# A change to a kernel

A Trainium2 kernel in raw Bass. Each change is traced through the code before it is run; then its result is given, and at the end why.

## The inputs

From the reference program:

~~~python
D_MODEL = 2048
BATCH = 1
SEQ = 256
DEPTH = 1
N_MEM = 256
NORM_EPS = 1e-6
SSD_WIDTH = D_MODEL // 2
SSD_HEAD_DIM = 64
SSD_HEADS = SSD_WIDTH // SSD_HEAD_DIM
SSD_GROUPS = 2
SSD_HEADS_PER_GROUP = SSD_HEADS // SSD_GROUPS
SSD_STATE = 128
SSD_CONV = 4
SSD_CHUNK = 128
SSD_CONV_DIM = SSD_WIDTH + 2 * SSD_GROUPS * SSD_STATE
SSD_IN = SSD_WIDTH + SSD_CONV_DIM + SSD_HEADS
RWKV_WIDTH = D_MODEL - SSD_WIDTH
RWKV_HEAD_DIM = 64
RWKV_HEADS = RWKV_WIDTH // RWKV_HEAD_DIM
RWKV_DECAY_RANK = 96
RWKV_AAA_RANK = 96
RWKV_GATE_RANK = 256
RWKV_IN = 3 * RWKV_WIDTH + RWKV_DECAY_RANK + RWKV_AAA_RANK + RWKV_GATE_RANK
RWKV_LN_EPS = 64e-5
MIX_WIDTH = SSD_WIDTH + RWKV_WIDTH
D_IN = SSD_IN + RWKV_IN
XATTN_HEADS = 4
XATTN_HEAD_DIM = D_MODEL // XATTN_HEADS
D_FF = 4 * D_MODEL
GRID_W = 64
CTX_LEN = 256
D_MIX = D_MODEL
HEAD_DIM = 128
NA_WIDTH = D_MIX // 2
NA_HEADS = NA_WIDTH // HEAD_DIM
NA_KH = 8
NA_KW = 16
FN_WIDTH = D_MIX // 4
FN_GROUPS = 4
HY_ORDER = 2
HY_BANDS = 16
def setup_inputs(seed=0):
    out = dict(first_inputs(seed))
    for name, value in second_inputs(seed + 1).items():
        if name != "x":
            out[name + "_2"] = value
    return out
def setup_inputs(seed=0):
    import zlib
    import numpy as np
    out = dict(_drawn_inputs(seed))
    spreads = {}
    factors = {'norm_mix_g': 2.709,
     'ssd_conv_b': 6.753,
     'ssd_norm_g': 4.999,
     'rwkv_w2': 7.308,
     'rwkv_a0': 4.184,
     'rwkv_k_k': 4.581,
     'rwkv_k_a': 3.123,
     'rwkv_ln_w': 8.0,
     'rwkv_ln_b': 8.0,
     'norm_x_g': 8.0,
     'norm_mem_g': 8.0,
     'norm_ffn_g': 3.398,
     'final_norm_g': 2.852,
     'norm1_g_2': 8.0,
     'norm2_g_2': 21.844,
     'na_rpb_2': 64.0,
     'hy_conv_b_2': 40.078,
     'hy_b1_2': 7.274,
     'hy_b2_2': 8.0,
     'hy_freq_2': 8.0,
     'hy_bias_2': 8.0,
     'mix_norm_g_2': 35.392,
     'ffn_conv_b_2': 24.304,
     'final_norm_g_2': 20.679}
    for name, (base, spread) in spreads.items():
        noise = np.random.default_rng([zlib.crc32(name.encode()), seed]).standard_normal(out[name].shape)
        drawn = base * np.exp(spread * noise) if base else spread * noise
        out[name] = jnp.asarray(drawn.astype(out[name].dtype))
    for name, factor in factors.items():
        out[name] = (out[name] * factor).astype(out[name].dtype)
    return out
~~~

## The kernel

This version passes the check below. Parts that the changes do not touch are left out, as marked.

~~~python
from contextlib import ExitStack
from itertools import accumulate, islice
import concourse.bass as bass
from concourse import mybir
F32 = mybir.dt.float32
F32R = mybir.dt.float32r
ACT = mybir.ActivationFunctionType
ALU = mybir.AluOpType
AX_X = mybir.AxisListType.X
ADD, SUB, MUL, MAX, MIN = ALU.add, ALU.subtract, ALU.mult, ALU.max, ALU.min
P = 128
T = 256
# ... lines 13 to 35 left out
MATS = ["ident", "ones", "bones"]
MATS1 = ["cm", "l1", "t1", "t2", "t4", "t8", "t16", "t32", "strict", "incl"]
def offsets(items):
    out, at = {}, 0
# ... lines 40 to 46 left out
    def up(self, *points):
        self.n += self.by
        for point in points:
            self.points[point] = self.n
        return self.sem, self.by
    def at(self, *point):
        return self.sem, self.points.get(point[0] if len(point) == 1 else point, self.by)
    def now(self):
        return self.sem, self.n
# ... lines 56 to 110 left out
    for _ in range(n):
# ... lines 112 to 116 left out
    for _ in range(n):
# ... lines 118 to 133 left out
def bc(ap, axis, shape):
    return ap.unsqueeze(axis).to_broadcast(shape)
def build(nc, A_, out):
    top = ExitStack()
    with top:
# ... lines 139 to 144 left out
        def scope(side="left"):
            st = ExitStack()
            return st, lambda name, shape, dt=F32: st.enter_context(nc.sbuf_tensor(name, shape, dt, side=side))
        base, new = scope()
        PSUM = top.enter_context(nc.psum_tensor("psum", [P, 8, 512], F32))
# ... lines 150 to 156 left out
        MT = new("mats", [P, len(MATS) * P])
# ... lines 158 to 161 left out
        ident, ones, bones = (MT[:, i * P:(i + 1) * P] for i in range(3))
# ... lines 163 to 242 left out
        XT = new("xt", [P, 16, T])
# ... lines 244 to 301 left out
        TMA = new("tma", [P, 8, T])
        ACA = new("acca", [P, T])
        SQA = new("sqa", [P, 2, T])
        RSA = new("rsa", [P, 2, T])
# ... lines 306 to 314 left out
        def col(name, j=0, rows=P):
            return PK[0:rows, off[name] + j:off[name] + j + 1]
# ... lines 317 to 323 left out
        res, xat, ctx, ff1, sn = (Stage(count, n) for n in ("res", "xattn", "ctx", "ffn1", "norm2"))
# ... lines 325 to 329 left out
        d_xt, d_kx, d_cx, d_ms, d_df, d_fc, d_sp, d_out = (landing(n) for n in ("xt", "kx", "cx", "ms", "df", "fc", "sp", "out"))
# ... lines 331 to 367 left out
        PL = {}
# ... lines 369 to 397 left out
        def view(t, i):
            _, m, n = chunks[i]
# ... lines 400 to 402 left out
        def final(name):
# ... lines 404 to 410 left out
        def product_done(e, name):
            e.wait_ge(*mm.at("chunk", final(name)))
# ... lines 413 to 457 left out
        def gemm_p(e, blocks, pairs, need, starts=None, carry=None):
            for bi, (g, c0, n, ids) in enumerate(blocks):
                at = starts(n) if starts else [128 * j for j in range(n // 128)]
                for ci, (i, k0, m) in enumerate(ids):
# ... lines 462 to 468 left out
                    for j, s in enumerate(at):
                        for r, (XH, XL) in enumerate(pairs):
                            q = j * len(pairs) + r
                            o = tile_of(g, q)
                            for kk in range(m):
                                k = k0 + kk
                                last = i == ids[-1][0] and kk == m - 1
                                e.matmul(o, w_hi[:, kk, s:s + 128], XH[:, k, :], start=k == 0 and q % 2 == 0, stop=False,
                                         skip_group_check=True)
# ... lines 478 to 518 left out
        def gemm_tok_p(e, blocks, lhs, need):
            for bi, (g, c0, n, ids) in enumerate(blocks):
                for i, k0, m in ids:
# ... lines 522 to 527 left out
                    for r, (XH, XL, sl) in enumerate(lhs):
                        o = tok_tile(g, r, n)
                        for kk in range(m):
                            k = k0 + kk
                            last = i == ids[-1][0] and kk == m - 1
                            e.matmul(o, XH[:, k, sl], w_hi[:, kk, 0:n], start=k == 0 and r * n % 512 == 0, stop=False,
                                     skip_group_check=True)
# ... lines 535 to 557 left out
        def ada_first_a(e):
            for g in range(4):
                e.dma_start(X0[:, 4 * g:4 * g + 4, :], A_["x"][:, 4 * g:4 * g + 4, :]).then_inc(*d_x0[g].up("all"))
            e.dma_start(MT[:, :], A_["mats"]).then_inc(*d_mt.up("all"))
# ... lines 562 to 565 left out
        def ada_first_v(e):
            e.wait_ge(*d_mt.at("all"))
            e.reduce_max(CB[:, :], ident.rearrange("p (c r) -> p r c", r=32)[:, 0:2, :], AX_X).then_inc(*ada.v.up("comb"))
# ... lines 569 to 610 left out
        def modulation_v(e, n):
            e.wait_ge(*ada.p.at("mod", n))
            e.tensor_tensor(MOD[:, 4 * n:4 * n + 4, :], PSUM[:, ada_bank(n), 0:8].rearrange("p (n c) -> p n c", c=2),
                            bc(cols_of("ada_b", 4 * n, 4), 2, [P, 4, 2]), ADD).then_inc(*ada.v.up(("mod", n)))
# ... lines 615 to 622 left out
        def rows_v(e, n, ci, ids):
# ... lines 624 to 636 left out
            if ci == 7:
                e.wait_ge(*ada.v.now())
                e.tensor_tensor(a[:, 0, :], a[:, 0, :], a[:, 1, :], ADD).then_inc(*ada.v.up(("acc", n)))
# ... lines 640 to 651 left out
        def gather_p(e, n, acc):
            e.wait_ge(*ada.v.at("acc", n))
# ... lines 654 to 656 left out
        def mod_p(e, name, acc, weight=None):
# ... lines 658 to 666 left out
        def norm_a(e, s, src, tmp, rs, n_eps, H, gain=None, shift=None, need=None):
# ... lines 668 to 677 left out
            e.wait_ge(*s.p.at("ss"))
            e.activation(rs, PSUM[:, 4, 0:T], ACT.Sqrt, bias=col("eps6"), scale=1.0 / 2048).then_inc(*s.a.up("rt"))
            yield
            yield from normed_a(e, s, tmp, H, gain, shift)
        def normed_a(e, s, tmp, H, gain, shift):
            for g in range(4):
# ... lines 684 to 687 left out
                e.wait_ge(*s.v.at("scaled", g))
# ... lines 689 to 712 left out
        def norm_p(e, s, tmp, need=None):
# ... lines 714 to 722 left out
            x.then_inc(*s.p.up("ss"))
# ... lines 724 to 730 left out
        def norm_v(e, s, src, tmp, rs, H, L, gain, shift, free=None, gains=None):
# ... lines 732 to 737 left out
            e.wait_ge(*s.a.at("rt"))
            e.reciprocal(rs, rs).then_inc(*s.v.up("rs"))
# ... lines 740 to 744 left out
        def normed_v(e, s, src, tmp, rs, H, L, gain, shift):
# ... lines 746 to 749 left out
            for g in range(4):
# ... lines 751 to 758 left out
                x.then_inc(*s.v.up(("scaled", g)))
# ... lines 760 to 766 left out
        def sums_a(e, s, src, tmp, rs, rc=None, weight=None):
# ... lines 768 to 775 left out
            e.wait_ge(*s.p.at("ss"))
# ... lines 777 to 779 left out
            x.then_inc(*s.a.up("rt"))
# ... lines 781 to 787 left out
        def sums_p(e, s, tmp, column=False, weight=None):
# ... lines 789 to 796 left out
            x.then_inc(*s.p.up("ss"))
            yield weight
        def sums_v(e, s, rs, rc=None, weight=None):
            yield from idle(7, weight)
            e.wait_ge(*s.a.at("rt"))
# ... lines 802 to 804 left out
            x.then_inc(*s.v.up("rs"))
# ... lines 806 to 842 left out
        def spectrum_p(e):
            d = [HD[:, i, :] for i in range(3)]
            yield
            for layer, (wt, rhs) in enumerate(((FW1, ZT[:, :]), (FW2, d[2]))):
                if layer == 0:
                    e.wait_ge(*d_h1.at("all"))
                    e.wait_ge(*fn.a.at("rt"))
# ... lines 850 to 927 left out
        def ssd_evac_v(e, g, q, t, what):
            e.wait_ge(*mm.at("tile", g, q))
            if t == 0:
                e.wait_ge(*fn.v.at("rs"))
# ... lines 932 to 949 left out
        def ssd_v(e):
# ... lines 951 to 983 left out
            for c in range(2):
# ... lines 985 to 987 left out
                e.tensor_tensor(XD[:, c, :].rearrange("p (h d) -> p h d", d=64),
                                PSUM[:, 4 + 2 * c:6 + 2 * c, :].rearrange("p b (h d) -> p (b h) d", d=64),
                                bc(DTT[:, c, :], 2, [P, 16, 64]), MUL).then_inc(*ssd.v.up(("xd", c)))
                yield
            for c in range(2):
# ... lines 993 to 998 left out
                for b in range(4, 8):
                    h4 = slice(4 * b - 16, 4 * b - 12)
                    e.tensor_tensor(E[:, h4, :], csb[:, h4, :], bc(CST[:, c, h4], 2, [P, 4, P]), SUB).then_inc(*ssd.v.up(("seg", c, b)))
# ... lines 1002 to 1010 left out
                if c == 0:
                    e.wait_ge(*ssd.a.at("de"))
                    e.tensor_tensor(XE.rearrange("p (h d) -> p h d", d=64), XD[:, 0, :].rearrange("p (h d) -> p h d", d=64),
                                    bc(DE[:, 0, :], 2, [P, 16, 64]), MUL).then_inc(*ssd.v.up("xe"))
# ... lines 1015 to 1039 left out
            for g in range(2):
                yield
                e.wait_ge(*ssd.a.at("rg", g))
                e.reciprocal(RGS[:, g, :], RGS[:, g, :]).then_inc(*ssd.v.up())
# ... lines 1044 to 1050 left out
        def ssd_a(e):
            for n, j in enumerate(CONV):
                e.wait_ge(*ssd.v.at("conv", n))
                e.activation(XB[:, j, 3:T + 3], AC[:, j % 2, :], ACT.Silu, bias=col("conv_b", j)).then_inc(*ssd.a.up(("xs", n)))
# ... lines 1055 to 1058 left out
            e.activation(d[1], d[1], ACT.Exp, scale=-1.0).then_inc(*ssd.a.up())
            yield
            e.wait_ge(*ssd.a.now())
            e.activation(d[1], d[1], ACT.Ln, bias=col("one", rows=16)).then_inc(*ssd.a.up("ln"))
# ... lines 1063 to 1104 left out
            for g in range(2):
                e.wait_ge(*ssd.p.at("ss", g))
                e.activation(RGS[:, g, :], PSUM[:, 4 + g, 0:T], ACT.Sqrt, bias=col("eps6"), scale=1.0 / 512).then_inc(*ssd.a.up(("rg", g)))
# ... lines 1108 to 1113 left out
        def ssd_p(e):
# ... lines 1115 to 1189 left out
            for g in range(2):
# ... lines 1191 to 1193 left out
                x.then_inc(*ssd.p.up(("ss", g)))
# ... lines 1195 to 1234 left out
        def mixing_g(e):
            e.tensor_tensor(M1C[:, 1:10, 0:64], M1C[:, 1:10, 0:64], M1C[:, 1:10, 64:128], ADD).then_inc(*rw.g.up())
            e.tensor_tensor(M1C[:, 0, 0:64], ident[:, 0:64], ident[:, 64:128], ADD).then_inc(*rw.g.up("masks"))
# ... lines 1238 to 1242 left out
        def half_g(e, hf):
# ... lines 1244 to 1255 left out
            e.wait_ge(*rw.v.at("rt", hf))
# ... lines 1257 to 1281 left out
            if hf:
                e.wait_ge(*rw.p.at("s3", 1))
                e.dma_start(XT[:, :, :], A_["x"]).then_inc(*d_xt.up("all"))
            yield f"half{hf}"
        def pair_g(e, hf, tq):
# ... lines 1287 to 1301 left out
            e.tensor_tensor(EP[:, tq, :].rearrange("p (j c) -> p j c", c=64), bc(mask["eye"], 1, [P, 4, 64]),
                            bc(PCE[:, :, 1 + tq], 2, [P, 4, 64]), MUL).then_inc(*rw.g.up(("ep", *t.key)))
# ... lines 1304 to 1315 left out
        def half_v(e, hf):
# ... lines 1317 to 1336 left out
            e.wait_ge(*rw.a.at("rt", hf))
# ... lines 1338 to 1342 left out
            e.reciprocal(RN[:, 0, :], RN[:, 0, :]).then_inc(*rw.v.up(("rn", hf)))
            e.wait_ge(*rw.v.at("pce", hf))
            e.tensor_tensor(RT[:, :, :], RT[:, :, :], rr, MUL).then_inc(*rw.v.up(("rt", hf)))
# ... lines 1346 to 1375 left out
            e.reciprocal(IC[:, 0, :], IC[:, 0, :]).then_inc(*rw.v.up(("sd", hf)))
# ... lines 1377 to 1389 left out
        def pair_v(e, hf, tq):
# ... lines 1391 to 1405 left out
            e.tensor_tensor(by24(t.XT), both_banks(tq, 1), m24("t1"), MUL).then_inc(*rw.v.up())
            e.tensor_tensor(by24(t.MK), both_banks(tq, 0), m24("incl"), MUL).then_inc(*rw.v.up(("mk", *t.key)))
            e.wait_ge(rw.v.sem, rw.v.n - 1)
            e.tensor_tensor(by8(t.XT), by8(t.XT), m8("eye"), ADD).then_inc(*rw.v.up(("xt", *t.key, 1)))
            yield 0.5
            for s in LEVELS:
# ... lines 1412 to 1414 left out
                e.tensor_tensor(t.XT, t.XT, PSUM[:, t.b0, :], ADD).then_inc(*rw.v.up(("xt", *t.key, s)))
# ... lines 1416 to 1433 left out
        def half_a(e, hf):
# ... lines 1435 to 1462 left out
            e.activation(RT[:, :, :], CC[:, :, :], ACT.Exp).then_inc(*rw.a.up(("rt", hf)))
            e.activation(CC[:, :, :], CC[:, :, :], ACT.Exp, scale=-1.0).then_inc(*rw.a.up(("ec", hf)))
            yield 0.5
            e.wait_ge(*rw.p.at("n2", hf))
            e.activation(RN[:, 0, :], PSUM[:, 4, 0:T], ACT.Sqrt).then_inc(*rw.a.up(("rn", hf)))
# ... lines 1468 to 1484 left out
            e.activation(IC[:, 0, :], PSUM[:, 6, 0:T], ACT.Sqrt, bias=col("eps64"), scale=1.0 / 64).then_inc(*rw.a.up(("sd", hf)))
# ... lines 1486 to 1529 left out
        def to_heads(e, bank, src, what):
            for half in range(2):
                if half:
                    e.wait_ge(*rw.p.at(what, "left"))
                for j in (half, 2 + half):
                    r = slice(32 * j, 32 * j + 32)
                    for q in range(2):
                        at = 32 * j + 16 * q
                        x = e.matmul(PSUM[64 * q:64 * q + 64, bank + j // 2, T * half:T * half + T], ident[r, at:at + 1].to_broadcast([32, 64]),
# ... lines 1539 to 1625 left out
        def pair_p(e, hf, tq):
# ... lines 1627 to 1630 left out
            def turned(b, src, name, swapped=False):
                for j in range(4):
                    if swapped and j % 2:
                        for c in range(2):
                            ts = slice(128 * tq + 64 * c, 128 * tq + 64 * c + 64)
                            x = e.matmul(PSUM[64 - 64 * c:128 - 64 * c, b, 128 * j:128 * j + 128], src[:, j, ts], ident, start=True,
                                         stop=True)
                    else:
                        x = e.transpose(PSUM[:, b, 128 * j:128 * j + 128], src[:, j, tsl], ident)
# ... lines 1640 to 1650 left out
            def one(b, h, c, left, left_at, right, right_at, at, rows, out):
# ... lines 1652 to 1654 left out
            def by_parity(half, left, left_at, right, right_at, rows, out):
                for i in range(4):
                    for b, j in ((0, i // 2 * 2), (1, i // 2 * 2 + 1)):
                        q = i % 2
                        for c in range(2):
                            x = one(b0 + b, 2 * j + q, c, left, left_at, right, right_at, T * half + 128 * q + 64 * (j // 2), rows, out)
                return x
            def step_xt(h):
                for c in range(2):
                    x = one(b0, h, c, t.Z, slot, t.XT, slot, slot(h), 1, 1)
                return x
            def step_x(h):
                for c in range(2):
                    x = one(b1, h, c, t.XT, slot, t.Z, slot, slot(h), 1, 0)
                return x
            def outer(half, terms, chunks_of):
                for n, (left, left_at, right, right_at) in enumerate(terms):
                    for h in range(8):
                        q, j = h % 2, h // 2
                        for c in chunks_of:
                            x = e.matmul(PSUM[64 * q:64 * q + 64, b0 + c, T * half + 64 * j:T * half + 64 * j + 64],
                                         cell(left, c, left_at(h)), cell(right, c, right_at(h)), stop=n == len(terms) - 1,
                                         start=len(terms) == 1 or half == 0 and n == 0 and j == 0, skip_group_check=True)
# ... lines 1678 to 1734 left out
            by_parity(0, t.XT, slot, t.A, natural, 1, 0)
            by_parity(1, t.XT, slot, t.LV, slot, 1, 0).then_inc(*rw.p.up(("qw", *key)))
# ... lines 1737 to 1755 left out
        def xv_evac_a(e, g, r, bi, n, what):
# ... lines 1757 to 1759 left out
            e.activation(stage(u), tok_tile(g, r, n), ACT.Copy, scale=RC2[:, 2 * r:2 * r + 1]).then_inc(*ev_a.up((what, g)))
# ... lines 1761 to 1772 left out
        def add_v(e, name, g, q, t, what, scale=None):
            e.wait_ge(*mm.at("tile", g, q))
            for n, half in enumerate((second_of(g, q), first_of(g, q))):
                if n:
                    e.wait_ge(*ev_v.now())
                if scale is None:
                    x = e.tensor_tensor(XT[:, t, :], half, XT[:, t, :], ADD)
                else:
                    x = e.scalar_tensor_tensor(XT[:, t, :], half, scale(t), XT[:, t, :], MUL, ADD)
                x.then_inc(*(ev_v.up((what, g), ("x", name, t)) if n else ev_v.up()))
        def first_part_v(e, g, q, t, what):
            e.wait_ge(*mm.at("tile", g, q))
            e.scalar_tensor_tensor(XT[:, t, :], tile_of(g, q), MOD[:, 32 + t, 0:1], XT[:, t, :], MUL, ADD).then_inc(*ev_v.up((what, g)))
        def squares_a(e, name, t, acc, sq, key, gain=None):
            e.wait_ge(*ev_v.at("x", name, t))
            if t > 2:
                e.wait_ge(*res.g.at(key, name, t - 2))
            e.activation(acc if t == 0 else sq[:, t % 2, :], XT[:, t, :], ACT.Square,
                         scale=1.0 if gain is None else gain(t)).then_inc(*res.a.up((key, name, t)))
        def squares_g(e, name, t, acc, sq, key):
            if t:
                e.wait_ge(*res.a.at(key, name, t))
                if t > 1:
                    e.wait_ge(*res.g.at(key, name, t - 1))
                e.tensor_tensor(acc, acc, sq[:, t % 2, :], ADD).then_inc(*res.g.up((key, name, t)))
        def operand_a(e, name, t, gain):
            e.activation(GH[:, t, :], XT[:, t, :], ACT.Copy, scale=col(gain, t)).then_inc(*res.a.up(("hi", name, t)))
        def operand_v(e, name, t, gain):
            e.wait_ge(*res.a.at("hi", name, t))
            e.scalar_tensor_tensor(GL[:, t, :], XT[:, t, :], col(gain, t), GH[:, t, :].bitcast(F32), MUL,
                                   SUB).then_inc(*res.v.up(("lo", name, t)))
        def next_a(e, name, t, gain):
            squares_a(e, name, t, ACC[:, :], SQ2, "acc")
            operand_a(e, name, t, gain)
# ... lines 1807 to 1819 stand in the diff
        def factor_v(e, name, rs):
            e.wait_ge(*res.a.at("rt", name))
            e.reciprocal(rs, rs).then_inc(*res.v.up(("rs", name)))
        def xhead_p(e, hd):
            for st in range(2):
                u = 2 * hd + st
                e.wait_ge(*ev_v.at("q", 4 * hd + 3))
                if u == 0:
                    e.wait_ge(*d_kx.at("all"))
                    e.wait_ge(*res.a.at("rt", "out"))
# ... lines 1830 to 1836 left out
            for st in range(2):
# ... lines 1838 to 1840 left out
                for m in range(2):
                    x = e.transpose(PSUM[:, 4 + st, 128 * m:128 * m + 128], p[:, 128 * m:128 * m + 128], ident)
# ... lines 1843 to 1853 left out
        def xhead_v(e, hd):
# ... lines 1855 to 1862 left out
            for st in range(2):
# ... lines 1864 to 1866 left out
                e.reciprocal(s[:, 3:4], s[:, 2:3]).then_inc(*xat.v.up())
# ... lines 1868 to 1876 left out
        def xhead_a(e, hd):
            if hd == 0:
                product_done(e, "out")
            for st in range(2):
# ... lines 1881 to 1885 left out
                e.activation(TM[:, u % 4, :], PSUM[:, 4 + st, 0:T], ACT.Exp, bias=s[:, 1:2], scale=XSC,
# ... lines 1887 to 1901 left out
        def q_evac_v(e, g, q, t, what):
            e.wait_ge(*ev_a.at("q", t))
            e.tensor_tensor(QT[:, t, :], first_of(g, q), QT[:, t, :], ADD).then_inc(*ev_v.up((what, g)))
            if t == 0:
                e.wait_ge(*res.v.at("rs", "out"))
# ... lines 1907 to 1911 left out
        def up_evac_v(e, i, g, q, t, what):
# ... lines 1913 to 1915 left out
            if i == 0 and t == 0:
                e.wait_ge(*res.v.at("rs", "xo"))
            e.wait_ge(*ev_v.now())
            e.scalar_tensor_tensor(r, r, 0.0, RS[:, 0, :], MAX, MUL).then_inc(*ev_v.up(("up", i, t)))
# ... lines 1920 to 1939 left out
        def both_squares_a(e, t):
            squares_a(e, "dn3", t, ACC[:, :], SQ2, "acc")
            squares_a(e, "dn3", t, AC2[:, :], TM, "acc2", lambda t: col("final_g", t))
        def both_squares_g(e, t):
            squares_g(e, "dn3", t, ACC[:, :], SQ2, "acc")
# ... lines 1945 to 1954 left out
        def inner_a(e):
            xa, xb = SQ2[:, 0, :], SQ2[:, 1, :]
            yield from idle(2)
            factor_a(e, "dn3", RS[:, 0, :])
            yield
            e.wait_ge(*inn.v.at("xa"))
            e.activation(xb, xa, ACT.Sqrt, bias=col("eps6"), scale=1.0 / 2048).then_inc(*inn.a.up("xb"))
            yield
            yield from normed_a(e, inn, TM, GH, lambda j: GS[:, 1, j:j + 1], lambda j: MOD[:, j, 0:1])
            for _ in range(4):
                yield
        def inner_v(e):
            rx, xa, xb = RS[:, 0, :], SQ2[:, 0, :], SQ2[:, 1, :]
            yield from idle(2)
            factor_v(e, "dn3", rx)
            yield
            e.wait_ge(*res.v.now())
            e.tensor_tensor(xa, rx, rx, MUL).then_inc(*inn.v.up())
            e.wait_ge(*inn.v.now())
            e.wait_ge(*res.p.at("ss", "acc2", "dn3"))
            e.tensor_tensor(xa, xa, PSUM[:, 5, 0:T], MUL).then_inc(*inn.v.up("xa"))
            e.wait_ge(*inn.a.at("xb"))
            e.reciprocal(xb, xb).then_inc(*inn.v.up())
# ... lines 1978 to 1982 left out
            yield from normed_v(e, inn, XT, TM, RS[:, 1, :], GH, GL, None, True)
            for j in range(16):
                x = e.scalar_tensor_tensor(XT[:, j, :], XT[:, j, :], col("final_g", j), rx, MUL, MUL)
# ... lines 1986 to 2002 left out
        def na_g(e, h):
# ... lines 2004 to 2008 left out
            e.dma_start(BI[:, h % 2, :, :], A_["bias"][h].rearrange("(a p) t -> p a t", p=P)).then_inc(*d_bi[h % 2].up(("head", h)))
# ... lines 2010 to 2012 left out
            e.tensor_tensor(BI[:, h % 2, :, :], BI[:, h % 2, :, :], MS[:, :, :], ADD).then_inc(*nat.g.up(("bias", h)))
            for _ in range(8):
# ... lines 2015 to 2030 left out
        def na_turn_p(e, u):
# ... lines 2032 to 2034 left out
            for k in range(4):
                x = e.transpose(PSUM[:, 5, 128 * k:128 * k + 128], weights_of(u)[:, 128 * k:128 * k + 128], ident)
# ... lines 2037 to 2055 left out
        def na_score_v(e, u):
# ... lines 2057 to 2062 left out
            e.wait_ge(*nat.g.at("bias", h))
# ... lines 2064 to 2068 left out
        def na_share_v(e, u):
            p, s = weights_of(u), SM6[:, u % 8, :]
            e.wait_ge(*nat.a.at("e", u))
            e.reciprocal(s[:, 3:4], s[:, 2:3]).then_inc(*nat.v.up())
# ... lines 2073 to 2089 left out
        def na_exp_a(e, u):
            p, s = weights_of(u), SM6[:, u % 8, :]
            e.wait_ge(*nat.v.at("m", u))
            e.activation(p, p, ACT.Exp, bias=s[:, 1:2], accum_out=s[:, 2:3]).then_inc(*nat.a.up(("e", u)))
# ... lines 2094 to 2152 left out
        def group_a(e, a_, b_, n, bank):
            for k in range(a_, b_, 4):
# ... lines 2155 to 2160 left out
                if k:
                    e.wait_ge(*mgd.p.at("ss", k - 4))
                e.activation(TMX[:, :, :], Y2[:, k:k + 4, :], ACT.Square).then_inc(*mgd.a.up(("sq", k)))
                yield
            e.wait_ge(*mgd.p.at("ss", b_ - 4))
            if a_:
                e.wait_ge(*mgd.v.at("scaled", a_ - 4))
            e.activation(RG[:, :], PSUM[:, bank, 0:T], ACT.Sqrt, bias=col("eps6"), scale=1.0 / n).then_inc(*mgd.a.up(("rt", a_)))
            yield
        def group_p(e, a_, b_, n, bank):
            for k in range(a_, b_, 4):
                yield
                e.wait_ge(*mgd.a.at("sq", k))
                for j in range(4):
                    x = e.matmul(PSUM[:, bank, 0:T], ones, TMX[:, j, :], start=k == a_ and j == 0, stop=k + j == b_ - 1)
                x.then_inc(*mgd.p.up(("ss", k)))
            yield
        def group_v(e, a_, b_, n, bank):
            for k in range(a_, b_, 4):
                yield
            e.wait_ge(*mgd.a.at("rt", a_))
            e.reciprocal(RG[:, :], RG[:, :]).then_inc(*mgd.v.up())
            e.wait_ge(*mgd.v.now())
            for k in range(a_, b_, 4):
                for j in range(k, k + 4):
                    x = e.scalar_tensor_tensor(Y2[:, j, :], Y2[:, j, :], col("mix_g", j), RG[:, :], MUL, MUL)
                x.then_inc(*mgd.v.up(("scaled", k)))
            yield
        def merged_high(e, k):
            if k < 8:
                e.wait_ge(*mm.at("chunk", PL["fh"][-1][3][k // 2 + 1][0]))
            e.wait_ge(*mgd.v.at("scaled", k))
# ... lines 2193 to 2207 left out
        def conv_a(e, a_, b_):
            for j in range(a_, b_):
                e.wait_ge(*hyn.v.at("conv", j))
                e.activation(HY[:, j, 1:T + 1], CA[:, j % 2, :], ACT.Identity, bias=col("hy_cb", j)).then_inc(*hyn.a.up(("conv", j)))
# ... lines 2212 to 2239 left out
        def hyena_a(e):
            yield from conv_a(e, 8, 12)
            for o in range(2):
# ... lines 2243 to 2246 left out
                for _ in range(7):
# ... lines 2248 to 2262 left out
        def hyena_p(e):
            yield from idle(4)
            for o in range(2):
# ... lines 2266 to 2269 left out
                for tq in range(2):
                    for j in range(4):
                        x = e.transpose(PSUM[:, 4 + tq, 128 * j:128 * j + 128], HY[:, j, 1 + 128 * tq:129 + 128 * tq], ident)
# ... lines 2273 to 2292 left out
        def shift2(j):
            return MOD[:, 48 + j, 0:1]
        def gain2(j):
            return GS[:, 2, j:j + 1]
        def tmp2(g):
# ... lines 2298 to 2304 stand in the diff
            for g in range(1, 4):
                t = tmp2(g)
                e.wait_ge(*sn.v.at("scaled", g))
                for j in range(4):
                    x = e.activation(t[:, j, :], t[:, j, :], ACT.Identity, bias=shift2(4 * g + j), scale=gain2(4 * g + j))
                x.then_inc(*sn.a.up(("shifted", g)))
                e.wait_ge(*sn.a.now())
                e.activation(GH[:, 4 * g:4 * g + 4, :], t, ACT.Copy).then_inc(*sn.a.up(("hi", g)))
                if g < 3:
                    hi_to(e, reach(i0 + g - 1, 3))
# ... lines 2315 to 2321 stand in the diff
                                       SUB).then_inc(*sn.v.up(("lo1", j)))
# ... lines 2323 to 2335 stand in the diff
            low_one(0)
            one(2)
            low_one(1)
            one(3)
            four(1)
# ... lines 2341 to 2381 left out
        def gate_post_a(e, i, t):
# ... lines 2383 to 2386 left out
            e.activation(GA[:, t, :], CV[:, t % 2, :], ACT.Gelu_apprx_tanh, bias=col("ff_cb", gt)).then_inc(*ff2.a.up(("gelu", gt)))
# ... lines 2388 to 2402 left out
        def uu_post_a(e, i, t):
            gt = 11 * i + t
            if t == 0 and i:
                product_done(e, f"dd{i - 1}")
            e.wait_ge(*ev_v.at("u", gt))
            e.activation(FH[:, t, :], UB[:, t % 4, :], ACT.Copy).then_inc(*ff2.a.up(("hi", gt)))
# ... lines 2409 to 2412 left out
        def sync(e):
            e.dma_start(PK[:, :], A_["pack"]).then_inc(*d_pk.up("all"))
            for i in range(len(chunks)):
                j = i - NR
                if j in summed:
                    e.wait_ge(*ada.v.at("sum", j))
# ... lines 2419 to 2427 stand in the diff
            side.beside(gemm_p(e, PL["in_ssd"], [(HH, HL)], lambda e, k: e.wait_ge(*fn.v.at("lo", k // 4))), RSPEC)
            side.rest()
            e.wait_ge(*spt.a.end())
            side = Side(ssd_p(e), then(psum_of_ssd_read, e), sums_p(e, mem, TM2, True), idle(12))
            side.beside(gemm_p(e, PL["in_rwkv"], [(HH, HL)], lambda e, k: None, lambda n: [0, 96] if n == 224 else [0, 128]), 1.25)
# ... lines 2433 to 2448 left out
            for b in range(4):
                side.beside(gemm_wide_p(e, PL["xq"][2 * b:2 * b + 2], GX, lambda e, k: None if b else e.wait_ge(*res.v.at("lo", "out", k)),
                                        (lambda e, ci: ci == 3 and factor_p(e, "out", ACC[:, :])) if b == 0 else None), 1.4)
# ... lines 2452 to 2454 left out
            for _ in gemm_wide_p(e, PL["xo"][2:], HX, lambda e, k: None):
                pass
            side = Side(idle(6), norm_p(e, ctx, TM, lambda e: e.wait_ge(*res.a.at("rt", "xo"))))
            extra = mod_p(e, "ada2", ACM, WA)
            for i in range(4):
# ... lines 2460 to 2462 left out
                side.beside(weave(gemm_wide_p(e, PL[f"up{i}"], GX, lambda e, k: None if i else e.wait_ge(*res.v.at("lo", "xo", k)),
                                              (lambda e, ci: ci == 3 and factor_p(e, "xo", ACC[:, :])) if i == 0 else None),
# ... lines 2465 to 2469 left out
            def inner_sums(e, ci):
                if ci == 1:
                    factor_p(e, "dn3", ACC[:, :])
                    factor_p(e, "dn3", AC2[:, :], 5, "acc2")
# ... lines 2474 to 2496 left out
            e.wait_ge(*mgd.a.at("rt", 0))
            side = Side(alternate(rest(), hyena_p(e)), group_p(e, 12, 16, 512, 4), idle(1))
            side.beside(gemm_p(e, PL["outa"], [(GH, GL)], lambda e, k: e.wait_ge(*mgd.v.at("lo", 4 * (k // 4)))), RHY)
            e.wait_ge(*fou.a.at("y", 3))
            e.wait_ge(*mgd.a.at("rt", 8))
            product = gemm_wide_p(e, PL["outb"], GX[:, 8:16, :], lambda e, k: e.wait_ge(*mgd.v.at("lo", 8 + 4 * (k // 4))))
# ... lines 2503 to 2509 stand in the diff
                    pass
                for _ in gemm_wide_p(e, PL[f"uu{i}"], GX, lambda e, k: None):
# ... lines 2512 to 2518 stand in the diff
                lo_to(e, g)
                x_low(e, g)
            side = Side(then(ada_first_v, e), sums_v(e, fn, RS1[:, :], None, 0.3), then(fn.ended, e), spectrum_v(e))
            side.beside(stream(e, lo_to, 2, PL["in_ssd"], ssd_evac_v, None, lambda e, ci: ci < 2 and x_low(e, 2 + ci)), RSPEC)
            side.rest()
# ... lines 2524 to 2543 left out
            def out_carry(e, ci):
                if ci < 2:
                    operand_v(e, "out", 14 + ci, "norm_x_g")
                if ci == 3:
                    factor_v(e, "out", RS[:, 0, :])
# ... lines 2549 to 2559 left out
            for _ in stream(e, lo_to, 2, PL["xo"][2:], lambda e, g, q, t, what: add_v(e, "xo", g, q, 4 + t, what),
                            lambda e, t: operand_v(e, "xo", 4 + t, "norm_ffn_g"), xo_first):
                pass
            def xo_carry(e, ci):
                if ci < 2:
                    operand_v(e, "xo", 14 + ci, "norm_ffn_g")
                if ci == 3:
                    factor_v(e, "xo", RS[:, 0, :])
# ... lines 2568 to 2607 left out
            product = stream(e, lo_to, 2, PL["outb"],
                             lambda e, g, q, t, what: add_v(e, "out2", g, q, t, what, lambda t: MOD[:, 32 + t, 0:1]))
            side.beside(part(product, 2), RHY)
            side.rest()
            mod_gain(e, 2, "norm2_g", 64, 0).then_inc(*sn.v.up("gain"))
# ... lines 2613 to 2616 left out
            for i in range(4):
                for _ in stream(e, lo_to, 2, PL[f"ga{i}"], lambda e, g, q, t, what: gate_evac_v(e, i, g, q, t, what),
                                lambda e, t: gate_post_v(e, i, t)):
                    pass
                for _ in stream(e, lo_to, 2, PL[f"uu{i}"], lambda e, g, q, t, what: uu_evac_v(e, i, g, q, t, what),
                                lambda e, t: uu_post_v(e, i, t), lambda e, ci: ci < 1 and gate_post_v(e, i, 10)):
                    pass
                for _ in stream(e, lo_to, 2, PL[f"dd{i}"],
# ... lines 2625 to 2636 stand in the diff
            for g in range(4):
                hi_to(e, min(g, 2))
                x_high(e, g)
            side = Side(idle(1), sums_a(e, fn, X0, TM1, RS1[:, :], None, 0.3), then(fn.ended, e), spectrum_a(e))
            side.beside(stream(e, hi_to, 3, PL["in_ssd"], None, gate_a), RSPEC)
# ... lines 2642 to 2663 left out
            def out_carry(e, ci):
                if ci < 2:
                    next_a(e, "out", 14 + ci, "norm_x_g")
                if ci == 3:
                    factor_a(e, "out", RS[:, 0, :])
# ... lines 2669 to 2676 left out
            for _ in stream(e, hi_to, 3, PL["xo"][2:], None, lambda e, t: next_a(e, "xo", 4 + t, "norm_ffn_g"),
                            lambda e, ci: ci < 4 and next_a(e, "xo", ci, "norm_ffn_g")):
                pass
            def xo_carry(e, ci):
                if ci < 2:
                    next_a(e, "xo", 14 + ci, "norm_ffn_g")
                if ci == 3:
                    factor_a(e, "xo", RS[:, 0, :])
            side = Side(idle(6), norm_a(e, ctx, CX, TM, RS[:, 1, :], "eps6", CH, lambda j: GS[:, 0, j:j + 1],
# ... lines 2686 to 2732 left out
            product = stream(e, hi_to, 3, PL["outb"], None, lambda e, t: squares_a(e, "out2", t, ACA[:, :], SQA, "acc"))
            side.beside(part(product, 2), RHY)
            side.rest()
            mgd.ended(e)
            hyn.ended(e)
            fou.ended(e)
            made(product)
            for t in range(13, 16):
# ... lines 2741 to 2746 stand in the diff
                    pass
                for _ in stream(e, hi_to, 3, PL[f"uu{i}"], lambda e, g, q, t, what: uu_evac_a(e, i, g, q, t, what), lambda e, t: uu_post_a(e, i, t),
# ... lines 2749 to 2760 stand in the diff
            load_filters(e)
            sums_g(e, fn, TM1)
            fn.ended(e)
            spectrum_g(e)
            spt.ended(e)
# ... lines 2766 to 2785 left out
            for t in range(16):
                squares_g(e, "out", t, ACC[:, :], SQ2, "acc")
            for t in range(16):
                squares_g(e, "xo", t, ACC[:, :], SQ2, "acc")
            xat.ended(e)
# ... lines 2791 to 2797 stand in the diff
            e.memset(HY[:, :, T + 1:T + 2], 0.0).then_inc(*fills.up("hpad"))
            for h in range(8):
                for _ in na_g(e, h):
                    pass
            nat.ended(e)
# ... lines 2803 to 2805 left out
            for _ in hyena_g(e):
                pass
            mgd.ended(e)
            hyn.ended(e)
            fou.ended(e)
            e.memset(GP[:, :, 0:1], 0.0).then_inc(*fills.up())
# ... lines 2812 to 2819 stand in the diff
            c.restart()
        with nc.Block() as block:
            @block.sync
            def _(e):
                sync(e)
            @block.tensor
            def _(e):
                tensor(e)
            @block.vector
            def _(e):
                vector(e)
            @block.scalar
            def _(e):
                scalar(e)
            @block.gpsimd
            def _(e):
                gpsimd(e)
def _layout(inp):
# ... lines 2838 to 2852 left out
    one = np.ones((128, 1), f)
    parts = {
# ... lines 2855 to 2863 left out
        "hy_bias": tiles(a["hy_bias_2"][0]), "final_g2": cols(a["final_norm_g_2"]), "hy_b1": padded(a["hy_b1_2"]),
        "hy_b2": padded(a["hy_b2_2"]), "hy_freq": padded(a["hy_freq_2"]), "one": one, "eps6": one * f(1e-6),
        "eps64": one * f(64e-5), "zero": np.zeros((128, 1), f),
    }
    d = {"pack": np.concatenate([parts[n] for n, _ in COLS], axis=1)}
    i = np.arange(128)
    r, c = i[:, None], i[None, :]
    d["mats"] = np.concatenate([np.eye(128), np.ones((128, 128)), (r // 64 == c // 64)], axis=1).astype(f)
# ... lines 2872 to 2915 left out
    d["bias"] = np.ascontiguousarray(a["na_rpb_2"][0][:, dr, dc])
# ... lines 2917 to 2935 left out
~~~

## The check

Each version is built for the chip and then run in the instruction-level simulator with its race detector on. The run must end, and the outputs must be finite and agree with the reference within bounds. A version can fail by a data race, a semaphore race, a deadlock, NaN or inf, wrong values, a read of memory that it has not written, or a refusal by the build. The simulator fills memory that was never written with NaN and refuses most reads of bytes that still belong to an earlier tile. The race detector takes semaphore waits and drains, with what follows from them, as order. Queue order serves between TensorE's matmuls and transposes, except in the row-tile case below; on another engine it does not order a compute instruction's write after an earlier compute instruction's read, whatever the distance. It also counts as data races, when nothing orders them, two engines on one PSUM bank and 32-partition quadrant, reads included; two matmuls from different row tiles of one tiling mode into one bank and quadrant; and two Pool instructions in which different Q7 cores both read or both write the same 16 partitions, the cores being counted from each operand's start partition. A wait on an engine's compute instruction covers its earlier compute instructions. Most reads of SBUF or PSUM bytes last written under another tensor's name are refused, padding included.

## Change 1, to the kernel above

~~~diff
--- before.py
+++ after.py
@@ -1807,13 +1807,30 @@
         def factor_p(e, name, acc, bank=4, key="acc"):
             e.wait_ge(*res.g.at(key, name, 15))
             e.matmul(PSUM[:, bank, 0:T], ones, acc, start=True, stop=True).then_inc(*res.p.up(("ss", key, name)))
-        def last_factor_p(e, name):
+        def token_factor_p(e, name, warm):
             e.wait_ge(*res.g.at("acc", name, 13))
-            e.matmul(PSUM[:, 4, 0:T], ones, ACA[:, :], start=True, stop=False)
+            for r in range(2):
+                e.matmul(PSUM[:, 4, 2 * r:2 * r + 2], ACA[:, 128 * r:128 * r + 128], ones[:, 0:2], start=r == 0, stop=False,
+                         skip_group_check=True)
             for t in (14, 15):
                 e.wait_ge(*res.a.at("acc", name, t))
-                x = e.matmul(PSUM[:, 4, 0:T], ones, SQA[:, t % 2, :], start=False, stop=t == 15)
+                for r in range(2):
+                    x = e.matmul(PSUM[:, 4, 2 * r:2 * r + 2], SQA[:, t % 2, 128 * r:128 * r + 128], ones[:, 0:2], start=False,
+                                 stop=t == 15, skip_group_check=True)
             x.then_inc(*res.p.up(("ss", "acc", name)))
+            e.wait_ge(*res.v.at("rs", name))
+            for r in range(2):
+                x = e.transpose(PSUM[:, 5, 128 * r:128 * r + 128], RSA[:, 1, 2 * r:2 * r + 1].to_broadcast([P, P]), ident)
+            x.then_inc(*res.p.up(("spread", name)))
+            for _ in range(warm):
+                e.matmul(PSUM[:, 6, 0:T], ones, MT[:, 0:T], start=True, stop=True)
+        def token_factor_a(e, name):
+            e.wait_ge(*res.p.at("ss", "acc", name))
+            e.activation(RSA[:, 1, 0:4], PSUM[:, 4, 0:4], ACT.Sqrt, bias=col("eps6"), scale=1.0 / 2048).then_inc(*res.a.up(("rt", name)))
+        def token_factor_v(e, name):
+            e.wait_ge(*res.a.at("rt", name))
+            e.reciprocal(RSA[:, 1, 0:4], RSA[:, 1, 0:4]).then_inc(*res.v.up(("rs", name)))
+            e.wait_ge(*res.p.at("spread", name))
         def factor_a(e, name, rs):
             e.wait_ge(*res.p.at("ss", "acc", name))
             e.activation(rs, PSUM[:, 4, 0:T], ACT.Sqrt, bias=col("eps6"), scale=1.0 / 2048).then_inc(*res.a.up(("rt", name)))
@@ -2298,7 +2315,7 @@
             return TMA[:, 4 * (g % 2):4 * (g % 2) + 4, :]
         def second_a(e, hi_to):
             i0 = PL["ga0"][0][3][0][0]
-            factor_a(e, "out2", RSA[:, 0, :])
+            token_factor_a(e, "out2")
             for j in range(4):
                 e.wait_ge(*sn.v.at("t", j))
                 e.activation(GH[:, j, :], TMA[:, j, :], ACT.Identity, bias=shift2(j)).then_inc(*sn.a.up(("h", j)))
@@ -2315,7 +2332,7 @@
         def second_v(e, lo_to):
             i0 = PL["ga0"][0][3][0][0]
             def one(j):
-                e.scalar_tensor_tensor(TMA[:, j, :], XT[:, j, :], gain2(j), RSA[:, 0, :], MUL, MUL).then_inc(*sn.v.up(("t", j)))
+                e.scalar_tensor_tensor(TMA[:, j, :], XT[:, j, :], gain2(j), PSUM[:, 5, 0:T], MUL, MUL).then_inc(*sn.v.up(("t", j)))
             def low_one(j):
                 e.wait_ge(*sn.a.at("h", j))
                 e.scalar_tensor_tensor(GL[:, j, :], TMA[:, j, :], shift2(j), GH[:, j, :].bitcast(F32), ADD,
@@ -2323,13 +2340,12 @@
             def four(g):
                 if g > 1:
                     e.wait_ge(*(sn.v.at("lo1", 3) if g == 2 else sn.v.at("lo", g - 2)))
-                e.tensor_tensor(tmp2(g), XT[:, 4 * g:4 * g + 4, :], bc(RSA[:, 0, :], 1, [P, 4, T]), MUL).then_inc(*sn.v.up(("scaled", g)))
+                e.tensor_tensor(tmp2(g), XT[:, 4 * g:4 * g + 4, :], bc(PSUM[:, 5, 0:T], 1, [P, 4, T]), MUL).then_inc(*sn.v.up(("scaled", g)))
             def low_four(g):
                 e.wait_ge(*sn.a.at("hi", g))
                 e.tensor_tensor(GL[:, 4 * g:4 * g + 4, :], tmp2(g), GH[:, 4 * g:4 * g + 4, :].bitcast(F32),
                                 SUB).then_inc(*sn.v.up(("lo", g)))
-            factor_v(e, "out2", RSA[:, 0, :])
-            e.wait_ge(*res.v.now())
+            token_factor_v(e, "out2")
             product_done(e, "outb")
             one(0)
             one(1)
@@ -2419,9 +2435,9 @@
                 elif j >= 0:
                     e.wait_ge(*mm.at("chunk", j))
                 e.dma_start(raw(i), chunks[i][0]).then_inc(*w_in[i % NR].up())
-            for j in range(3, 16, 4):
-                e.wait_ge(*sn.v.at("final", j))
-                e.dma_start(out[:, j - 3:j + 1, :], XT[:, j - 3:j + 1, :]).then_inc(*d_out.up())
+            for g in (0, 2, 1, 3):
+                e.wait_ge(*(sn.g if g == 1 else sn.v).at("final", g))
+                e.dma_start(out[:, 4 * g:4 * g + 4, :], XT[:, 4 * g:4 * g + 4, :]).then_inc(*d_out.up())
             e.wait_ge(*d_out.end())
         def tensor(e):
             side = Side(then(lambda e: e.wait_ge(*d_mt.at("all")), e), sums_p(e, fn, TM1, False, 0.3), idle(1), spectrum_p(e))
@@ -2503,7 +2519,7 @@
             side.beside(part(product, 2), RHY)
             side.rest()
             made(product)
-            last_factor_p(e, "out2")
+            token_factor_p(e, "out2", 3)
             for i in range(4):
                 for _ in gemm_wide_p(e, PL[f"ga{i}"], GX, lambda e, k: None if i else e.wait_ge(*(sn.v.at("lo1", k) if k < 4 else sn.v.at("lo", k // 4))),
                                      None, i == 0):
@@ -2512,7 +2528,7 @@
                     pass
                 for _ in gemm_wide_p(e, PL[f"dd{i}"], FX, lambda e, k: e.wait_ge(*ff2.v.at("lo", 11 * i + k))):
                     pass
-            factor_p(e, "dd3", ACA[:, :])
+            token_factor_p(e, "dd3", 0)
         def vector(e):
             lo_to = Ahead(split_lo)
             for g in range(2):
@@ -2625,12 +2641,11 @@
                                 lambda e, g, q, t, what: add_v(e, f"dd{i}", g, q, t, what, lambda t: MOD[:, 80 + t, 0:1]), None,
                                 lambda e, ci: ci < 1 and uu_post_v(e, i, 10)):
                     pass
-            factor_v(e, "dd3", RSA[:, 0, :])
-            e.wait_ge(*res.v.now())
-            for j in range(16):
-                x = e.scalar_tensor_tensor(XT[:, j, :], XT[:, j, :], col("final_g2", j), RSA[:, 0, :], MUL, MUL)
-                if j % 4 == 3:
-                    x.then_inc(*sn.v.up(("final", j)))
+            token_factor_v(e, "dd3")
+            for g in (0, 2, 3):
+                e.wait_ge(*sn.a.at("weighed", 4 * g + 3))
+                e.tensor_tensor(XT[:, 4 * g:4 * g + 4, :], XT[:, 4 * g:4 * g + 4, :], bc(PSUM[:, 5, 0:T], 1, [P, 4, T]),
+                                MUL).then_inc(*sn.v.up(("final", g)))
         def scalar(e):
             ada_first_a(e)
             hi_to = Ahead(split_hi)
@@ -2741,6 +2756,16 @@
                 squares_a(e, "out2", t, ACA[:, :], SQA, "acc")
             e.wait_ge(*sn.v.at("gain"))
             second_a(e, hi_to)
+            def weighed_a(e, t):
+                e.activation(XT[:, t, :], XT[:, t, :], ACT.Copy, scale=col("final_g2", t)).then_inc(*sn.a.up(("weighed", t)))
+            def last_post_a(e, t):
+                squares_a(e, "dd3", t, ACA[:, :], SQA, "acc")
+                weighed_a(e, t)
+            def last_carry_a(e, i, ci):
+                if ci == 0:
+                    uu_post_a(e, i, 10)
+                if i == 3 and ci == 1:
+                    e.activation(RSA[:, 1, 4:5], col("one"), ACT.Sqrt)
             for i in range(4):
                 for _ in stream(e, hi_to, 3, PL[f"ga{i}"], lambda e, g, q, t, what: gate_evac_a(e, i, g, q, t, what),
                                 lambda e, t: gate_post_a(e, i, t)):
@@ -2749,12 +2774,16 @@
                                 lambda e, ci: ci < 1 and gate_post_a(e, i, 10)):
                     pass
                 for _ in stream(e, hi_to, 3, PL[f"dd{i}"], None,
-                                (lambda e, t: squares_a(e, "dd3", t, ACA[:, :], SQA, "acc")) if i == 3 else None,
-                                lambda e, ci: ci < 1 and uu_post_a(e, i, 10)):
+                                (lambda e, t: last_post_a(e, t)) if i == 3 else None,
+                                lambda e, ci: last_carry_a(e, i, ci)):
                     pass
             for t in range(14, 16):
                 squares_a(e, "dd3", t, ACA[:, :], SQA, "acc")
-            factor_a(e, "dd3", RSA[:, 0, :])
+            weighed_a(e, 14)
+            token_factor_a(e, "dd3")
+            weighed_a(e, 15)
+            e.wait_ge(*res.p.at("spread", "dd3"))
+            e.activation(RSA[:, 0, :], PSUM[:, 5, 0:T], ACT.Copy).then_inc(*sn.a.up("spread"))
         def gpsimd(e):
             ada_first_g(e)
             e.wait_ge(*d_x0[3].at("all"))
@@ -2791,7 +2820,7 @@
             e.dma_start(CX[:, :, :], A_["ctx"]).then_inc(*d_cx.up("all"))
             for _ in norm_g(e, ctx, TM):
                 pass
-            for t in range(16):
+            for t in range(14):
                 both_squares_g(e, t)
             e.wait_ge(*ada.v.at("mod", 23))
             e.memset(HY[:, :, 0:1], 0.0).then_inc(*fills.up())
@@ -2812,8 +2841,10 @@
             e.memset(GP[:, :, T + 1:T + 2], 0.0).then_inc(*fills.up("gpad"))
             for t in range(14):
                 squares_g(e, "out2", t, ACA[:, :], SQA, "acc")
-            for t in range(16):
+            for t in range(14):
                 squares_g(e, "dd3", t, ACA[:, :], SQA, "acc")
+            e.wait_ge(*sn.a.at("spread"))
+            e.tensor_tensor(XT[:, 4:8, :], XT[:, 4:8, :], bc(RSA[:, 0, :], 1, [P, 4, T]), MUL).then_inc(*sn.g.up(("final", 1)))
         for program in (sync, tensor, vector, scalar, gpsimd):
             program(Dry())
         for c in counts:
~~~

### Trace

1. The diff, hunk by hunk.
- `last_factor_p` becomes `token_factor_p`: matmuls into PSUM bank 4 columns 0:4, transposes into bank 5, `warm` matmuls into bank 6. New `token_factor_a` and `token_factor_v` work on `RSA[:, 1, 0:4]`.
- `second_a` and `second_v` use the new helpers. `one` and `four` read `PSUM[:, 5, 0:T]` instead of `RSA[:, 0, :]`.
- `sync` stores groups 0, 2, 1, 3, waiting on `sn.v` or `sn.g` ("final", g).
- `tensor` calls `token_factor_p` for "out2" (3 warm matmuls) and "dd3" (none).
- `vector` ends with three four-tile multiplies that read bank 5.
- `scalar` adds `weighed_a`, a dummy Sqrt into `RSA[:, 1, 4:5]`, and a copy of bank 5 into `RSA[:, 0, :]`.
- `gpsimd`: the `both_squares_g` loop goes from 16 to 14 trips, the "dd3" loop from 16 to 14, and a multiply on `XT[:, 4:8, :]` is added.

2. Is the column sum right? For r=0 the stationary operand is `ACA[:, 0:128]` and the moving one `ones[:, 0:2]`, so output partition p holds the sum for token p, in columns 0 and 1. For r=1 tokens 128..255 go to columns 2 and 3. The r=0 start clears the bits of the whole bank, so r=1 with start=False overwrites columns 2:4, as the Trainium skill's PSUM page states. The t=14 and t=15 terms then accumulate from `SQA` slots 0 and 1. The arithmetic is sound.

3. Does the accumulator hold the right tiles? Pool runs t=0..13 and does nothing at t=0. TensorE waits for `("acc", name, 13)`, then for ACT's 14 and 15. ACT's t=15 square waits for Pool's 13, which has read slot 1. All sixteen tiles are counted for "out2" and "dd3".

4. Is the spread right? The ACT Sqrt waits for the "ss" point, and the reciprocal waits for "rt". TensorE waits for "rs" and transposes column 2r broadcast to [128, 128]; every output row then holds the factor along tokens. Bank 5 columns 0:128 and 128:256 are filled before "spread". V waits for "spread" before reading. A VectorE input from PSUM alongside one from SBUF is legal. The dummy Sqrt writes column 4 only, outside 0:4.

5. Is the weighting of `XT` ordered? For "dd3", `last_post_a` squares tile t and then copies it with a scale. The square and the copy both only read the unweighted tile before the in-place write, but the square precedes the copy on ACT with no wait. The square's read and the copy's write of one tile form a write after a read on ACT. The check says queue order does not serve for that on an engine other than TensorE. For t up to 14, `squares_a(t)` increments `res.a`, yet `weighed_a(t)` waits for nothing, and no wait for that square on ACT is printed between them. This is already a suspected data race.

6. Which engines read bank 5 at the end? V runs `token_factor_v(e, "dd3")`, ending in the wait for "spread", then for g in (0, 2, 3):
 `e.wait_ge(*sn.a.at("weighed", 4 * g + 3))`
 `e.tensor_tensor(XT..., XT..., bc(PSUM[:, 5, 0:T], 1, [P, 4, T]), MUL)`
ACT runs `weighed_a(e, 15)`, then
 `e.wait_ge(*res.p.at("spread", "dd3"))`
 `e.activation(RSA[:, 0, :], PSUM[:, 5, 0:T], ACT.Copy)`.
Is there an edge between them? V's g=0 waits for weighed 3, g=2 for weighed 11 and g=3 for weighed 15. All of these precede ACT's copy. ACT's copy waits only for TensorE's "spread". V never waits for `sn.a` "spread"; Pool alone does. ACT never waits for `sn.v` "final". So V's three reads and ACT's read of bank 5 on all four quadrants are unordered. The check counts two engines on one bank and quadrant as a race, reads included, and the skill's PSUM page measures a ScalarE read with a VectorE read as a collision. This holds on every schedule.

7. Does Pool's last multiply hold? It waits for `sn.a` "spread", which follows weighed 4..7 on ACT. It reads `RSA[:, 0, :]` in SBUF, not PSUM. V leaves group 1 alone, and `sync` takes `sn.g` for g=1. That part closes.

8. Does the shorter `both_squares_g` loop keep "dn3" whole? `inner_sums` still calls `factor_p(e, "dn3", ACC[:, :])` and the `AC2` form, and `factor_p` waits for `res.g.at(key, name, 15)`. That point is now never recorded. `at` ends in `self.points.get(..., self.by)`, so the wait falls back to one increment, long since reached. `factor_p` sums only the accumulator, so tiles 14 and 15 are missing from both sums. The reciprocal root is wrong by several percent, and the TensorE read of `ACC` has lost its order after Pool's additions. Whether another wait on chunks orders it with Pool's t=13 rests on lines left out. This gives wrong values at least, and possibly a race earlier than step 6.

9. Is the "out2" spread exposed the same way? ACT's `second_a` reads bank 4 and then waits for `sn.v` points; V alone reads bank 5 there. Whether the `ga` products later write bank 5 rests on unprinted tile maps. The warm matmuls write bank 6, and TensorE follows `side.rest()`; the earlier readers of that bank are in left-out lines.

10. Weighing. The "dn3" loss makes values wrong, and its missing wait probably lets TensorE read `ACC` while Pool still writes it. The unordered bank 5 reads by ACT and V are certain from printed lines. The race detector should speak before any comparison with the reference. The forecast is a data race, with wrong values as the runner-up.

Verdict before the run: it fails with a data race (chance of passing: 2 in 100).

### Result

The version failed with a data race.

~~~text
RaceCondition: Single-core race (core 0)
READ(acc4) without proper synchronization with prior op WRITE(acc4) which is Pool instruction #141, but this READ is only synchronized with Pool instructions through #138.
Prior Instruction I-34800 :  PL TensorTensor wait:S[s_res_pool]>=53 out=[dt.float32@acc4_set:[[256, 128], [1, 256]]] in=[dt.float32@acc4_set:[[256, 128], [1, 256]], dt.float32@sq4_set+256:[[512, 128], [1, 256]]] op=AluOpType.add  update:S[s_res_pool]++1
Current Instruction I-15478 :  PE Matmult wait:S[s_res_pool]>=1 out=[dt.float32@psum_set+2048:[[4096, 128], [1, 256]]] in=[dt.float32@acc4_set:[[256, 128], [1, 256]], dt.float32@mats_set+128:[[384, 128], [1, 128]]] start_tensor_calc=True stop_tensor_calc=True tile_size=(128, 128) tile_position=(0, 0)  update:S[s_res_pe]++1
~~~

## Trying a fix

Step 8 found it: the matmul reading `acc4` with `s_res_pool>=1` is `factor_p` for "dn3", and Pool #141 is an addition into `ACC`. The loop needs its 16 trips. Steps 5 and 6 name further missing orders, on `XT` and bank 5, mended by two waits.

~~~diff
--- before.py
+++ after.py
@@ -2643,4 +2643,5 @@
                     pass
             token_factor_v(e, "dd3")
+            e.wait_ge(*sn.a.at("spread"))
             for g in (0, 2, 3):
                 e.wait_ge(*sn.a.at("weighed", 4 * g + 3))
@@ -2758,4 +2759,5 @@
             second_a(e, hi_to)
             def weighed_a(e, t):
+                e.wait_ge(*res.a.at("acc", "dd3", t))
                 e.activation(XT[:, t, :], XT[:, t, :], ACT.Copy, scale=col("final_g2", t)).then_inc(*sn.a.up(("weighed", t)))
             def last_post_a(e, t):
@@ -2821,5 +2823,5 @@
             for _ in norm_g(e, ctx, TM):
                 pass
-            for t in range(14):
+            for t in range(16):
                 both_squares_g(e, t)
             e.wait_ge(*ada.v.at("mod", 23))
~~~

With 16 trips the point for tile 15 exists again, so both "dn3" sums wait and are whole. Each weighing follows its square, and the Vector reads of bank 5 follow the scalar copy, which waits for no later Vector work, so no cycle arises. The main risk is a left-out tile map: the `ga0` product, or the last tiles of `dd3`, may share bank 4 or 5 with the new sums and spreads. A pass is likelier than not. Chance of passing: 80 in 100.

The patched version passed the check.

The pass confirms the 16 trips together with the two waits; no run tested a hunk alone, and the patched version was not run on a chip. The loop hunk cures the reported fault. Neither message nor run shows that the waits were needed. The wait for "spread" keeps VectorE's multiplies of groups 0 and 2 from running beside `weighed_a(e, 15)`, though neither needs tile 15. ACT's copy could wait for `sn.v` "final" 3 instead. The shorter "dd3" loop stays.

## Why change 1 failed

The rule that decides comes from the message: a read on one engine needs an order, by a wait of its own or by what follows from other waits, after the other engine's earlier write. The kernel's 16 trips protected these lines, by recording the awaited point. The restored trips give the wait its true value and return both tiles to the sums. A chip would be harmed, since the engines are independent (the Trainium skill's overview), and the sums lack tiles 14 and 15 in any order.

The trace in hindsight. The outcome was rested first on step 6, the ACT and VectorE reads of bank 5. That pair is unordered by the printed lines, but the message does not name it. The patched version orders it, so no run tests the pair alone.

Step 8 held the real cause, but left the race open on left-out lines, and the message settles that. Step 10 put it behind bank 5, with "certain" for bank 5 and "probably" for `ACC`, but the message names `ACC`.

Step 5's pair has no order in the printed lines of change 1 either. The message does not name it, and the patched version adds a wait there, so its pass says nothing of that pair alone. Step 8's "several percent" assumes tiles of similar size.

To carry over. When a loop that records semaphore points is shortened, look up every wait on the dropped indices, and read what the lookup returns for a missing key. Here the default of one increment turned a needed wait into one already met.
